# A change to a kernel

A Trainium2 kernel in Tile for eight cores. Each change is traced through the code before it is run; then its result is given, and at the end why.

## The inputs

From the reference program:

~~~python
D_MODEL = 1024
BATCH = 1
SEQ = 1024
DEPTH = 1
DEC_BATCH = 1
DEC_SEQ = 1024
PAST_LEN = 128
GRID_W = 64
MIX_WIDTH = D_MODEL
MLSTM_WIDTH = MIX_WIDTH // 2
MLSTM_HEADS = 4
MLSTM_HEAD_DIM = MLSTM_WIDTH // MLSTM_HEADS
MLSTM_CHUNK = 128
NA_WIDTH = MIX_WIDTH - MLSTM_WIDTH
NA_HEAD_DIM = 64
NA_HEADS = NA_WIDTH // NA_HEAD_DIM
NA_MAX_KH = 8
NA_KW = 16
N_GATE_COLS = 2 * 2 * MLSTM_HEADS
IN_SPLITS = (MLSTM_WIDTH, MLSTM_WIDTH, MLSTM_WIDTH, MLSTM_WIDTH, N_GATE_COLS, NA_WIDTH, NA_WIDTH, NA_WIDTH)
IN_COLS = sum(IN_SPLITS)
IN_SPLIT_POINTS = tuple(int(s) for s in np.cumsum(IN_SPLITS)[:-1])
N_EXPERTS = 16
EC_CAPACITY_FACTOR = 2
D_EXPERT = D_MODEL
N_MOD = 6
RMS_EPS = 1e-6
kernel_name = "hymba_mlstm_natten_ec_encoder"
_drawn_inputs = setup_float32
def setup_float32(seed: int = 0) -> dict:
    key = jax.random.key(0)
    ks = jax.random.split(key, 24)
    nrm = lambda k, shape, s: jax.random.normal(k, shape, jnp.float32) * s
    gain = lambda k, shape: 1.0 + 0.05 * jax.random.normal(k, shape, jnp.float32)
    b_i = nrm(ks[10], (DEPTH, 2, MLSTM_HEADS), 0.1)
    b_f = jnp.linspace(3.0, 6.0, MLSTM_HEADS) + nrm(ks[11], (DEPTH, 2, MLSTM_HEADS), 0.1)
    return {
        'x_prompt': nrm(ks[0], (BATCH, SEQ, D_MODEL), 1.0),
        'x_sample': nrm(ks[1], (DEC_BATCH, DEC_SEQ, D_MODEL), 1.0),
        'c_prompt': nrm(ks[2], (BATCH, D_MODEL), 1.0),
        'c_sample': nrm(ks[3], (DEC_BATCH, D_MODEL), 1.0),
        'w_ada': nrm(ks[4], (DEPTH, D_MODEL, N_MOD * D_MODEL), 0.5 * D_MODEL ** -0.5),
        'b_ada': nrm(ks[5], (DEPTH, N_MOD * D_MODEL), 0.01),
        'g_pre_mix': gain(ks[6], (DEPTH, D_MODEL)),
        'g_post_mix': gain(ks[7], (DEPTH, D_MODEL)),
        'w_in': nrm(ks[8], (DEPTH, D_MODEL, IN_COLS), D_MODEL ** -0.5),
        'b_gates': jnp.stack([b_i, b_f], axis=2),
        'g_mlstm': gain(ks[12], (DEPTH, MLSTM_HEADS, MLSTM_HEAD_DIM)),
        'na_rel_bias': nrm(ks[13], (DEPTH, NA_HEADS, 2 * NA_MAX_KH - 1, 2 * NA_KW - 1), 0.1),
        'w_out': nrm(ks[14], (DEPTH, MIX_WIDTH, D_MODEL), MIX_WIDTH ** -0.5),
        'g_pre_ffn': gain(ks[15], (DEPTH, D_MODEL)),
        'g_post_ffn': gain(ks[16], (DEPTH, D_MODEL)),
        'w_router': nrm(ks[17], (DEPTH, D_MODEL, N_EXPERTS), D_MODEL ** -0.5),
        'w_expert_gate': nrm(ks[18], (DEPTH, N_EXPERTS, D_MODEL, D_EXPERT), D_MODEL ** -0.5),
        'w_expert_up': nrm(ks[19], (DEPTH, N_EXPERTS, D_MODEL, D_EXPERT), D_MODEL ** -0.5),
        'w_expert_down': nrm(ks[20], (DEPTH, N_EXPERTS, D_EXPERT, D_MODEL), D_EXPERT ** -0.5),
    }
def setup_float32(seed=0):
    import zlib
    import numpy as np
    out = dict(_drawn_inputs(seed))
    spreads = {}
    factors = {'g_post_ffn': 4.048}
    for name, (base, spread) in spreads.items():
        noise = np.random.default_rng([zlib.crc32(name.encode()), seed]).standard_normal(out[name].shape)
        drawn = base * np.exp(spread * noise) if base else spread * noise
        out[name] = __import__('jax').numpy.asarray(drawn.astype(out[name].dtype))
    for name, factor in factors.items():
        out[name] = (out[name] * factor).astype(out[name].dtype)
    return out
def setup_inputs():
    return {k: jnp.asarray(v).astype(jnp.bfloat16) for k, v in setup_float32(0).items()}
~~~

## The kernel

This version passes the check below. Parts that the changes do not touch are left out, as marked.

~~~python
import numpy as np
import concourse.bass as bass
import concourse.tile as tile
from concourse import mybir
from concourse.kernels.custom_comms.mesh import tile_mesh_allgather_device, tile_mesh_alltoall_device, tile_mesh_reducescatter_device
F32 = mybir.dt.float32
I32 = mybir.dt.int32
F16 = mybir.dt.float16
BF = mybir.dt.bfloat16
AF = mybir.ActivationFunctionType
ALU = mybir.AluOpType
AX = mybir.AxisListType
ALL8 = ("core_a", "core_b", "hbm")
GROUP = [list(range(8))]
EPS = 1e-6
# ... lines 16 to 27 left out
CB_ID, CB_J, CB_TU, CB_TL, CB_ON, CB_BLK = 0, 128, 256, 384, 512, 640
CB_IOTA1, CB_MF, CB_MB, CB_SEL4, CB_SELQ = 768, 896, 1024, 1152, 1280
CB_J64 = 1792
CB_N = 1920
KW = 16 * 64 + 9 * 64
def _consts():
    import ml_dtypes
    p = np.arange(128)
    c = np.zeros((128, CB_N), np.float32)
    c[:, CB_ID : CB_ID + 128] = np.eye(128)
    c[:, CB_J : CB_J + 128] = np.eye(128)[::-1]
    c[p, CB_J64 + 64 * (p // 64) + 63 - p % 64] = 1.0
# ... lines 40 to 52 stand in the diff
    kc = np.arange(64)
    ok = (kc[None] >= cs[:, None]) & (kc[None] < cs[:, None] + 16)
    for x in range(16):
        for half in range(2):
            dr = x - half
            if 0 <= dr <= 14:
                m[64 * half : 64 * half + 64, x * 64 : x * 64 + 64] = np.where(ok, 0.0, NEG)
    for i in range(9):
        for half in range(2):
# ... lines 62 to 69 stand in the diff
        ids[r, :, 1] = r // 4
        ids[r, :, 2 + r % 4] = 1
        ids[r, :, 8 + 2 * r] = 1
        ids[r, :, 24 + 2 * r + 1] = 1
    return c.astype(ml_dtypes.bfloat16), m.astype(ml_dtypes.bfloat16), f, ids, np.arange(1024).astype(np.float16)[None], (p + 1).astype(np.float32)[:, None]
def kernel(tc, ins, outs):
    nc = tc.nc
    V, S, G, T, SY = nc.vector, nc.scalar, nc.gpsimd, nc.tensor, nc.sync
# ... lines 78 to 85 left out
    hid = pid % 4
    import contextlib
    st = contextlib.ExitStack()
    with st:
        P = st.enter_context(tc.sbuf_pool(name="persist", bufs=1))
        def big(dt=F32):
            return PB.tile([128, 1024], dt, name="big", tag="big")
        def small(shape, dt=F32):
            return PS.tile(shape, dt, name="small", tag="small")
# ... lines 95 to 97 left out
        cb = P.tile([128, CB_N], BF, name="cb")
        cf = P.tile([128, 8], I32, name="cf")
        slot1 = P.tile([128, 1], F32, name="slot1")
        iotat = P.tile([128, 1024], F16, name="iotat")
        ids = P.tile([128, 40], F32, name="ids")
        S.preload_act_table_set("natural_log_exp_and_others")
        eps = P.tile([128, 1], F32, name="eps")
        V.memset(eps[:], EPS)
        def rsqrt_mean(dst, ssq, n, scale):
            S.activation(out=dst, in_=ssq, func=AF.Ln, scale=scale, bias=eps[:, 0:1])
            S.activation(out=dst, in_=dst, func=AF.Exp, scale=-0.5)
        att_st = contextlib.ExitStack()
        ATT = att_st.enter_context(tc.sbuf_pool(name="att", bufs=1))
# ... lines 111 to 113 left out
        def sm(shape, dt=F32):
            return PA.tile(shape, dt, name="sm", tag="sm", bufs=3)
        c2 = P.tile([128, 2], BF, name="c2")
        SY.dma_start(out=c2[:, 0:1], in_=ins["c_prompt"][0, :].rearrange("(p o) -> p o", o=1))
        SY.dma_start(out=c2[:, 1:2], in_=ins["c_sample"][0, :].rearrange("(p o) -> p o", o=1))
        wada = P.tile([128, 6144], BF, name="wada", tag="W2")
        SY.dma_start(out=wada[:, 0:2048], in_=ins["w_ada"][0, :, 0:2048])
        SY.dma_start(out=cb[:], in_=cb_d[:])
        rows = P.tile([80, 128], BF, name="rows")
        G.dma_start(out=rows[0:48, :], in_=ins["b_ada"][0, :].rearrange("(j c) -> j c", c=128))
        for i, n in enumerate(("g_pre_mix", "g_post_mix", "g_pre_ffn", "g_post_ffn")):
            G.dma_start(out=rows[48 + 8 * i : 56 + 8 * i, :], in_=ins[n][0, :].rearrange("(j c) -> j c", c=128))
        G.dma_start(out=ids[:], in_=ids_d[bass.ds(pid, 1), :, :].rearrange("a p f -> (a p) f"))
# ... lines 127 to 131 left out
        xs = P.tile([128, 8, 1024], BF, name="xs", tag="W5")
# ... lines 133 to 147 left out
        def load_win(*names):
            for nme in names:
                c0, src, w = parts[nme]
                SY.dma_start(out=win[:, :, c0 : c0 + w], in_=src)
        id16 = P.tile([128, 128], F16, name="id16")
        V.tensor_copy(out=id16[:], in_=cb[:, CB_ID : CB_ID + 128])
        idb = cb[:, CB_ID : CB_ID + 128]
        cs = P.tile([128, 2], F32, name="cs")
        S.activation(out=cs[:], in_=c2[:], func=AF.Exp, scale=-1.0)
        V.tensor_scalar(out=cs[:], in0=cs[:], scalar1=1.0, scalar2=None, op0=ALU.add)
        V.reciprocal(out=cs[:], in_=cs[:])
        V.tensor_tensor(out=cs[:], in0=cs[:], in1=c2[:], op=ALU.mult)
        ch = P.tile([128, 4], F16, name="ch")
        V.tensor_copy(out=ch[:, 0:2], in_=cs[:])
        V.tensor_tensor(out=ch[:, 2:4], in0=cs[:], in1=ch[:, 0:2], op=ALU.subtract)
        modp = P.tile([128, 48, 2], F32, name="modp")
# ... lines 164 to 166 left out
        def ada(j0, j1):
# ... lines 168 to 173 left out
            dst = modg[:, 16 * j0 : 16 * j1].rearrange("p (a b) -> p a b", a=8)
            tile_mesh_allgather_device(tc, dst, modp[:, j0:j1, :].rearrange("p a b -> p (a b)"), "R p f -> S p R f", replica_groups=GROUP, stream="ada")
            return dst
        def ada_sum(j0, j1, dst):
            V.tensor_reduce(out=modT[:, j0:j1, :].rearrange("p a b -> p (a b)"), in_=dst.rearrange("p r f -> p f r"), axis=AX.X, op=ALU.add)
            V.tensor_tensor(out=modT[:, j0:j1, :], in0=modT[:, j0:j1, :], in1=vt[:, j0:j1].unsqueeze(2).to_broadcast([128, j1 - j0, 2]), op=ALU.add)
# ... lines 180 to 182 left out
        junk = P.tile([128, 1024], BF, name="junk")
        junk2 = ATT.tile([128, 1024], BF, name="junk2", tag="hm")
        dg = ATT.tile([128, 8, 128], F16, name="dg")
        hT = P.tile([128, 8, 1024], F16, name="hT", tag="W3")
# ... lines 187 to 189 left out
        def squares(hf):
            for t in range(4 * hf, 4 * hf + 4):
                if t % 2 == 0:
                    S.activation(out=junk[:], in_=xs[:, t, :], func=AF.Square, accum_out=ssq[:, t : t + 1])
                else:
                    V.tensor_tensor_reduce(out=junk2[:], in0=xs[:, t, :], in1=xs[:, t, :], scale=1.0, scalar=0.0, op0=ALU.mult, op1=ALU.add, accum_out=ssq[:, t : t + 1])
            h4 = slice(4 * hf, 4 * hf + 4)
            rsqrt_mean(rstd[:, h4], ssq[:, h4], 4, 1.0 / 1024)
        def diags(hf):
            for t in range(4 * hf, 4 * hf + 4):
                V.tensor_scalar(out=dg[:, t, :], in0=id16[:], scalar1=rstd[:, t : t + 1], scalar2=None, op0=ALU.mult)
        def transposes(hf):
            for kt in range(8):
                ph = bigA() if kt % 2 else sm([128, 512])
                for t in range(4):
                    tt_ = 4 * hf + t
                    T.matmul(ph[:, t * 128 : (t + 1) * 128], lhsT=xs[:, tt_, kt * 128 : (kt + 1) * 128], rhs=dg[:, tt_, :], start=True, stop=True)
                dst = hT[:, kt, hf * 512 : hf * 512 + 512]
                if kt % 2:
# ... lines 209 to 216 stand in the diff
        tab = ATT.tile([128, 2, KW], BF, name="tab")
        for hd in range(2):
            for half in range(2):
                r0 = 17 * hd + 1 - half
                SY.dma_start(
                    out=tab[64 * half : 64 * half + 64, hd, 0:1024].rearrange("p (x k) -> p x k", x=16),
                    in_=bass.AP(padd[:].tensor, r0 * 127, [[1, 64], [127, 16], [1, 64]]),
                )
        ey0 = P.tile([128, 2400], F32, name="ey0", tag="EY")
        mk = ey0[:, 768 : 768 + KW // 2].bitcast(BF)
        SY.dma_start(out=mk, in_=mk_d[:])
        bg = P.tile([128, 16], BF, name="bg")
        G.dma_start(out=bg[:], in_=ins["b_gates"].rearrange("a b c d -> a (b c d)").to_broadcast([128, 16]))
        gm = P.tile([128, 1], BF, name="gm")
        G.dma_start(out=gm[:], in_=ins["g_mlstm"][0, 0, :].rearrange("(p o) -> p o", o=1))
        load_win("km", "qm")
        SY.dma_start(out=wada[:, 2048:6144], in_=ins["w_ada"][0, :, 2048:6144])
        SY.dma_start(out=cf[:], in_=cf_d[:])
        SY.dma_start(out=slot1[:], in_=sl_d[:])
# ... lines 236 to 242 stand in the diff
        W = [None] * 6
        wout = P.tile([128, 8, 1024], BF, name="wout", tag="W5")
        SY.dma_start(out=wout[:], in_=ins["w_out"][0, :, :].rearrange("(kt p) f -> p kt f", p=128))
        xt = P.tile([128, 2, 1024], BF, name="xt", tag="xt")
        for s, n in enumerate(("x_prompt", "x_sample")):
            SY.dma_start(out=xt[:, s, :], in_=ins[n][0, bass.ds(pid * 128, 128), :])
        wr16 = P.tile([128, 8, 16], BF, name="wr16")
        SY.dma_start(out=wr16[:], in_=ins["w_router"][0, :, :].rearrange("(kt p) e -> p kt e", p=128))
        wr32 = P.tile([128, 8, 16], F32, name="wr32")
        load_w(0)
        pv = sm([128, 80], BF)
        T.transpose(pv[:], rows[:], idb[0:80, 0:80])
        V.tensor_copy(out=vt[:], in_=pv[:])
# ... lines 256 to 259 left out
        V.tensor_scalar(out=sel[:], in0=modT[:, 0:16, 0], scalar1=ids[:, 0:1], scalar2=None, op0=ALU.mult)
        V.scalar_tensor_tensor(out=sel[:], in0=modT[:, 0:16, 1], scalar=ids[:, 1:2], in1=sel[:], op0=ALU.mult, op1=ALU.add)
        V.scalar_tensor_tensor(out=A1[:], in0=sel[:, 8:16], scalar=1.0, in1=vt[:, 48:56], op0=ALU.add, op1=ALU.mult)
        transposes(0)
        cf32 = P.tile([128, 768], F32, name="cf32")
# ... lines 265 to 271 stand in the diff
            pj = bigA()
            for h2 in range(2):
                T.matmul(pj[:, h2 * 512 : (h2 + 1) * 512], lhsT=cb[:, CB_J64 : CB_J64 + 128], rhs=tab[:, hd, h2 * 512 : (h2 + 1) * 512], start=True, stop=True)
            V.tensor_tensor(out=tab[:, hd, 1024:1600], in0=pj[:, 192:768], in1=mk[:, 1024:1600], op=ALU.add)
            V.tensor_tensor(out=tab[:, hd, 0:1024], in0=pj[:], in1=mk[:, 0:1024], op=ALU.add)
        wk = P.tile([128, 4096], F32, name="wk", tag="W1")
        qm = ATT.tile([128, 1024], F16, name="qm")
        km = ATT.tile([128, 1024], F16, name="km")
        qn = ATT.tile([128, 2, 1024], F16, name="qn")
        kn = ATT.tile([128, 1024], F16, name="kn")
        G.memset(qn[64:128, 0, :], 0.0)
        G.memset(qn[0:64, 1, :], 0.0)
        def tproj(nme, h2):
            c0 = parts[nme][0]
            pt = sm([128, 512])
            for kt in range(8):
                T.matmul(pt[:], lhsT=win[:, kt, c0 : c0 + 128], rhs=hT[:, kt, h2 * 512 : (h2 + 1) * 512], start=(kt == 0), stop=(kt == 7))
            cs_ = slice(h2 * 512, (h2 + 1) * 512)
            if nme == "qm":
                S.activation(out=qm[:, cs_], in_=pt[:], func=AF.Copy, scale=128.0**-0.5)
            elif nme == "km":
                S.copy(out=km[:, cs_], in_=pt[:])
            elif nme == "qn":
                V.tensor_scalar(out=qn[0:64, 0, cs_], in0=pt[0:64, :], scalar1=0.125, scalar2=None, op0=ALU.mult)
                S.activation(out=qn[64:128, 1, cs_], in_=pt[64:128, :], func=AF.Copy, scale=0.125)
            else:
                (S.copy if h2 else V.tensor_copy)(out=kn[:, cs_], in_=pt[:])
        vv2 = ATT.tile([128, 8, 258], F16, name="vv2")
        vm = vv2[:, :, 0:129]
        vn = vv2[:, :, 129:257]
        G.memset(vv2[:, :, 128:129], 1.0)
        sg = wk[:, 3072:4096].rearrange("p (a b) -> p a b", a=8)
        graw = ATT.tile([128, 8, 16], F32, name="graw")
        def tokmajor(t):
            pt = sm([128, 400])
# ... lines 307 to 330 left out
        box = {}
# ... lines 332 to 374 left out
        def gate4p():
            pf = sm([128, 2, 8])
# ... lines 377 to 380 left out
            V.tensor_tensor(out=flr[:], in0=box["pf"][:], in1=bc[:], op=ALU.subtract)
# ... lines 382 to 392 left out
        def sig2():
# ... lines 394 to 396 left out
        def mk_E():
            box["E"] = P.tile([128, 2, 9216], F16, name="E", tag="EY")
        def ediag(d):
            E = box["E"]
            msk = cb[:, (CB_MF, CB_MB)[d] : (CB_MF, CB_MB)[d] + 128]
# ... lines 402 to 405 left out
        def eoff(a):
            E = box["E"]
            for d in range(2):
                lo, hi = ((a + 1) * 128, 1024) if d == 0 else (0, a * 128)
# ... lines 410 to 412 left out
        def mscore(a):
            E = box["E"]
            for h2 in range(2):
                ps = sm([128, 512])
                T.matmul(ps[:], lhsT=km[:, a * 128 : (a + 1) * 128], rhs=qm[:, h2 * 512 : (h2 + 1) * 512], start=True, stop=True)
                for d in range(2):
                    lo, hi = (a * 128, 1024) if d == 0 else (0, (a + 1) * 128)
                    lo, hi = max(lo, h2 * 512), min(hi, h2 * 512 + 512)
# ... lines 421 to 424 left out
        def mpv(b):
            E = box["E"]
# ... lines 427 to 439 left out
        mix = P.tile([128, 2, 1024], F16, name="mix", tag="mix")
# ... lines 441 to 458 left out
        def na2(i):
            p, mx, w0, nk = nst[i]
            pt = sm([128, 640], F16)
            for kb in range((nk + 127) // 128):
                w = min(128, nk - kb * 128)
                T.transpose(pt[0:w, kb * 128 : (kb + 1) * 128], p[:, kb * 128 : kb * 128 + w], id16[:])
            pT = ATT.tile([128, 640], F16, name="pT", bufs=2)
            ev = S.copy if i % 2 else V.tensor_copy
            ev(out=pT[:, 0:512], in_=pt[:, 0:512])
            if nk > 512:
                ev(out=pT[0:64, 512:640], in_=pt[0:64, 512:640])
            V.reciprocal(out=mx[:, 2:3], in_=mx[:, 1:2])
            nst[i] = (pT, mx, w0, nk)
        def na3(i):
# ... lines 473 to 475 left out
            for kb in range(nb):
                w = min(128, nk - kb * 128)
                T.matmul(po4[:, pr % 4, hd, :], lhsT=pT[0:w, kb * 128 : (kb + 1) * 128], rhs=vn[0:w, w0 // 2 + kb, hd * 64 : hd * 64 + 64], start=(kb == 0), stop=(kb == nb - 1))
            if hd == 0:
                box["hn"] = ATT.tile([128, 128], F16, name="hn", bufs=2)
            hn = box["hn"]
            V.tensor_scalar(out=hn[:, hd * 64 : hd * 64 + 64], in0=po4[:, pr % 4, hd, :], scalar1=mx[:, 2:3], scalar2=None, op0=ALU.mult)
            nst[i] = hn
        def na4(i):
            pr, hd = its[i]
            if hd == 0:
                return
            px = sm([128, 128], F16)
            T.transpose(px[:], nst[i][:], id16[:])
            V.tensor_copy(out=mix[:, 1, pr * 128 : (pr + 1) * 128], in_=px[:])
        def lw34():
# ... lines 492 to 498 stand in the diff
        vv = P.tile([128, 4, 2, 8], F32, name="vv")
        vvh = P.tile([128, 64], F16, name="vvh")
# ... lines 501 to 506 stand in the diff
            for s in range(2):
                V.tensor_tensor(out=vv[:, 0, s, :], in0=modT[:, 16:24, s], in1=vt[:, 56:64], op=ALU.mult)
                V.scalar_tensor_tensor(out=vv[:, 1, s, :], in0=modT[:, 32:40, s], scalar=1.0, in1=vt[:, 64:72], op0=ALU.add, op1=ALU.mult)
                V.tensor_copy(out=vv[:, 2, s, :], in_=modT[:, 24:32, s])
                V.tensor_tensor(out=vv[:, 3, s, :], in0=modT[:, 40:48, s], in1=vt[:, 72:80], op=ALU.mult)
            V.tensor_copy(out=vvh[:], in_=vv[:].rearrange("p a b c -> p (a b c)"))
            for s in range(2):
                G.tensor_tensor(out=wrA[:, s, :, :], in0=wr32[:], in1=vv[:, 1, s, :].unsqueeze(2).to_broadcast([128, 8, 16]), op=ALU.mult)
        def ada_d():
            pv2 = sm([64, 128], F16)
# ... lines 517 to 527 stand in the diff
            tokmajor(t)
        transposes(1)
        for t in range(4, 8):
            tokmajor(t)
        gate1()
# ... lines 533 to 547 left out
        tproj("qm", 0)
        ada_b()
        lw2()
        mk_E()
        tproj("qm", 1)
# ... lines 553 to 559 stand in the diff
        nbg = len(bgq)
        done = 0
        for i in range(19):
            if i < 16:
                na1(i)
# ... lines 565 to 578 left out
        rcv = P.tile([128, 2, 8, 128], F16, name="rcv", tag="rcv")
        tile_mesh_alltoall_device(tc, rcv[:, 1, :, :], mix[:, 1, :], "R p (S t) -> S p R t", replica_groups=GROUP, stream="na")
# ... lines 581 to 583 left out
        rsqrt_mean(rsm[:], sqm[:], 8, 1.0 / 128)
        gm32 = ATT.tile([128, 1], F32, name="gm32")
        V.tensor_copy(out=gm32[:], in_=gm[:])
        hb = ATT.tile([128, 8, 128], F16, name="hb", tag="dg")
        for hf in range(2):
            px = sm([128, 512], F16)
            for b in range(4 * hf, 4 * hf + 4):
                V.scalar_tensor_tensor(out=hb[:, b, :], in0=hm[:, b, :], scalar=rsm[:, b : b + 1], in1=sg[:, b, :], op0=ALU.mult, op1=ALU.mult)
                T.transpose(px[:, b % 4 * 128 : (b % 4 + 1) * 128], hb[:, b, :], id16[:])
            V.tensor_scalar(out=mix[:, 0, hf * 512 : hf * 512 + 512], in0=px[:], scalar1=gm32[:, 0:1], scalar2=None, op0=ALU.mult)
        tile_mesh_alltoall_device(tc, rcv[:, 0, :, :], mix[:, 0, :], "R p (S t) -> S p R t", replica_groups=GROUP, stream="ml")
        att_st.close()
        PB = st.enter_context(tc.psum_pool(name="psb", bufs=3))
# ... lines 597 to 625 stand in the diff
            S.activation(out=junk[:], in_=x1[:, s, :], func=AF.Square, accum_out=q2[:, s, 2:3])
            rsqrt_mean(q2[:, s, 3:4], q2[:, s, 2:3], 1, 1.0 / 1024)
            h2t = TOK.tile([128, 1024], F32, name="h2t", tag="h2t")
            V.tensor_copy(out=h2t[:, 0:512], in_=pt[:, 0:512])
            S.copy(out=h2t[:, 512:1024], in_=pt[:, 512:1024])
# ... lines 631 to 700 stand in the diff
        def xtrans(q):
            px = small([128, 1024], BF)
            for kt in range(8):
                T.transpose(px[:, kt * 128 : (kt + 1) * 128], xgs[q][:, kt * 128 : (kt + 1) * 128], idb)
            xTs[q] = TOK.tile([128, 8, 128], BF, name="xT", tag="xT", bufs=2)
            xv = xTs[q][:].rearrange("p a b -> p (a b)")
            V.tensor_copy(out=xv[:, 0:512], in_=px[:, 0:512])
            S.copy(out=xv[:, 512:1024], in_=px[:, 512:1024])
# ... lines 709 to 725 stand in the diff
            for kt in range(8):
                T.transpose(px[:, kt * 128 : (kt + 1) * 128], hids[q][:, kt * 128 : (kt + 1) * 128], idb)
            hTs[q] = TOK.tile([128, 8, 128], BF, name="hT2", tag="hT2", bufs=2)
            hv = hTs[q][:].rearrange("p a b -> p (a b)")
            V.tensor_copy(out=hv[:, 0:512], in_=px[:, 0:512])
            S.copy(out=hv[:, 512:1024], in_=px[:, 512:1024])
        yes = [None] * 4
# ... lines 733 to 742 stand in the diff
                    T.matmul(pd[:, h2 * 512 : (h2 + 1) * 512], lhsT=hTs[q][:, ft, :], rhs=W[3 * e + 2][:, ft, h2 * 512 : (h2 + 1) * 512], start=(ft == 0), stop=(ft == 7))
                if h2:
# ... lines 745 to 815 stand in the diff
~~~

## The check

Each version is built for the chip and then run in the instruction-level simulator with its race detector on. The run must end, and the outputs must be finite and agree with the reference within bounds. A version can fail by a data race, a semaphore race, a deadlock, NaN or inf, wrong values, a read of memory that it has not written, or a refusal by the build. The simulator fills memory that was never written with NaN and refuses most reads of bytes that still belong to an earlier tile. Tile gives a tile its slot at its first write; tiles of one tag take their slots in the order in which the code first writes them, while other ready work may be reordered; a deadlock over slots is found when the kernel is built.

## Change 1, to the kernel above

~~~diff
--- before.py
+++ after.py
@@ -40,13 +40,13 @@
     c[:, CB_TU : CB_TU + 128] = p[:, None] <= p[None]
     c[:, CB_TL : CB_TL + 128] = p[:, None] >= p[None]
     c[:, CB_ON : CB_ON + 128] = 1.0
-    c[:, CB_BLK : CB_BLK + 128] = (p[:, None] // 32) == (p[None] // 32)
+    c[:, CB_BLK : CB_BLK + 128] = (p[:, None] // 64) == (p[None] // 64)
     c[:, CB_IOTA1 : CB_IOTA1 + 128] = p[None] + 1
     c[:, CB_MF : CB_MF + 128] = np.where(p[:, None] <= p[None], 0.0, NEG)
     c[:, CB_MB : CB_MB + 128] = np.where(p[:, None] >= p[None], 0.0, NEG)
-    for q in range(4):
-        c[q, CB_SEL4 + 32 * q : CB_SEL4 + 32 * q + 32] = 1.0
-        c[32 * q, CB_SELQ + 128 * q : CB_SELQ + 128 * q + 128] = 1.0
+    for q in range(2):
+        c[q, CB_SEL4 + 64 * q : CB_SEL4 + 64 * q + 64] = 1.0
+        c[64 * q, CB_SELQ + 128 * q : CB_SELQ + 128 * q + 128] = 1.0
     m = np.full((128, KW), NEG, np.float32)
     cols = np.arange(64)
     cs = np.clip(cols - 8, 0, 48)
@@ -62,8 +62,8 @@
             if (half == 0 and i < 8) or (half == 1 and i >= 1):
                 m[64 * half : 64 * half + 64, 1024 + i * 64 : 1024 + i * 64 + 64] = np.where(ok, 0.0, NEG)
     f = np.zeros((128, 8), np.int32)
-    for k in range(6):
-        f[:, k] = (p % 32) << (25 - 5 * k)
+    for k in range(5):
+        f[:, k] = (p % 64) << (24 - 6 * k)
     ids = np.zeros((8, 128, 40), np.float32)
     for r in range(8):
         ids[r, :, 0] = 1 - r // 4
@@ -209,8 +209,8 @@
                     V.tensor_scalar(out=dst, in0=ph[:, 0:512], scalar1=A1[:, kt : kt + 1], scalar2=B1[:, kt : kt + 1], op0=ALU.mult, op1=ALU.add)
                 else:
                     S.activation(out=dst, in_=ph[:], func=AF.Identity, scale=A1[:, kt : kt + 1], bias=B1[:, kt : kt + 1])
+        V.tensor_copy(out=xs[:, 4, 0:1], in_=modp[:, 0, 0:1])
         squares(0)
-        V.tensor_copy(out=xs[:, 4, 0:1], in_=modp[:, 0, 0:1])
         load_x(4, 8)
         load_win("g", "vm", "vn", "o", "kn", "qn")
         SY.dma_start(out=padd[:], in_=padt[:])
@@ -236,7 +236,8 @@
         SY.dma_start(out=iotat[:], in_=io_d[:].to_broadcast([128, 1024]))
         we = [ins["w_expert_gate"], ins["w_expert_up"], ins["w_expert_down"]]
         def load_w(i):
-            W[i] = P.tile([128, 8, 1024], BF, name=f"w{i}", tag=f"W{i}")
+            if W[i] is None:
+                W[i] = P.tile([128, 8, 1024], BF, name=f"w{i}", tag=f"W{i}")
             src = we[i % 3][0, i // 3, :, :].rearrange("(kt p) f -> p kt f", p=128)
             for q in range(2):
                 SY.dma_start(out=W[i][:, q * 4 : q * 4 + 4, :], in_=src[:, q * 4 : q * 4 + 4, :])
@@ -265,7 +266,7 @@
         G.tensor_copy(out=cf32[:, 0:640], in_=cb[:, 0:640])
         G.tensor_copy(out=cf32[:, 640:768], in_=cb[:, CB_SEL4 : CB_SEL4 + 128])
         id32, j32, tu32, tl32, on32 = (cf32[:, i * 128 : (i + 1) * 128] for i in range(5))
-        sel4 = cf32[0:4, 640:768]
+        sel2 = cf32[0:2, 640:768]
         selq16 = P.tile([128, 512], F16, name="selq16")
         G.tensor_copy(out=selq16[:], in_=cb[:, CB_SELQ : CB_SELQ + 512])
         def tables(hd):
@@ -492,7 +493,6 @@
             load_w(3)
             load_w(4)
         def lw2():
-            load_w(2)
             V.tensor_copy(out=wr32[:], in_=wr16[:])
         def ada_b():
             box["mod_b"] = ada(16, 48)
@@ -501,6 +501,7 @@
         vvt = P.tile([64, 128], F16, name="vvt")
         wrA = P.tile([128, 2, 8, 16], F32, name="wrA")
         rb = P.tile([128, 2, 16], F32, name="rb")
+        rbs = P.tile([2, 16], F32, name="rbs")
         rowd = nc.dram_tensor("mod_rows", [64, 128], F16, kind="Internal")
         def ada_c():
             ada_sum(16, 48, box["mod_b"])
@@ -517,11 +518,19 @@
             T.transpose(pv2[:], vvh[:], id16[:])
             V.tensor_copy(out=vvt[:], in_=pv2[:])
             SY.dma_start(out=rowd[:], in_=vvt[:])
+            pr_ = sm([2, 16])
+            for kt in range(8):
+                T.matmul(pr_[:], lhsT=vv[:, 2, :, kt], rhs=wr32[:, kt, :], start=(kt == 0), stop=(kt == 7))
+            V.tensor_copy(out=rbs[:], in_=pr_[:])
+        def ada_e():
             pr_ = sm([128, 2, 16])
             for s in range(2):
-                for kt in range(8):
-                    T.matmul(pr_[:, s, :], lhsT=vv[:, 2, s, kt : kt + 1].to_broadcast([128, 128]), rhs=wr32[:, kt, :], start=(kt == 0), stop=(kt == 7))
+                T.matmul(pr_[:, s, :], lhsT=id32[0:2, s : s + 1].to_broadcast([2, 128]), rhs=rbs[:], start=True, stop=True)
             V.tensor_copy(out=rb[:], in_=pr_[:])
+            brow_t = P.tile([128, 8, 1024], F16, name="brow", tag="W2")
+            box["brow"] = brow_t
+            for a in range(0, 8, 2):
+                SY.dma_start(out=brow_t[:, a : a + 2, :], in_=bass.AP(rowd[:].tensor, a * 1024, [[0, 128], [1024, 2], [1, 1024]]))
         import functools
         pt_ = functools.partial
         for t in range(4):
@@ -553,7 +562,7 @@
         lw34()
         bgq = (
             [pt_(gate6, 0, 0), pt_(gate6, 0, 1), pt_(ediag, 0), pt_(gate6, 1, 0), pt_(eoff, 0), pt_(gate6, 1, 1), pt_(ediag, 1), pt_(eoff, 1)]
-            + [pt_(mscore, 0), pt_(eoff, 2), pt_(mscore, 1), pt_(eoff, 3), pt_(mscore, 2), pt_(eoff, 4), pt_(mscore, 3), ada_c, pt_(eoff, 5), pt_(mscore, 4), pt_(eoff, 6), pt_(mscore, 5), ada_d, pt_(eoff, 7), pt_(mscore, 6), sig2, pt_(mscore, 7)]
+            + [pt_(mscore, 0), pt_(eoff, 2), pt_(mscore, 1), pt_(eoff, 3), pt_(mscore, 2), pt_(eoff, 4), pt_(mscore, 3), ada_c, pt_(eoff, 5), pt_(mscore, 4), pt_(eoff, 6), pt_(mscore, 5), ada_d, pt_(eoff, 7), pt_(mscore, 6), ada_e, sig2, pt_(mscore, 7)]
             + [pt_(mpv, b) for b in range(8)]
         )
         tail = []
@@ -597,29 +606,31 @@
         PS = st.enter_context(tc.psum_pool(name="pss", bufs=2))
         TOK = st.enter_context(tc.sbuf_pool(name="tok", bufs=1, reuse_waits="tile"))
         EY = P.tile([128, 9216], F32, name="EY2", tag="EY")
-        brow = EY[:, 0:4096].bitcast(F16).rearrange("p (a b) -> p a b", a=8)
-        for a in range(0, 8, 2):
-            SY.dma_start(out=brow[:, a : a + 2, :], in_=bass.AP(rowd[:].tensor, a * 1024, [[0, 128], [1024, 2], [1, 1024]]))
-        load_w(1)
+        brow = box["brow"]
+        W[2] = EY[:, 0:4096].bitcast(BF).rearrange("p (a b) -> p a b", a=8)
+        yp0 = EY[:, 4096:8192].bitcast(BF).rearrange("p (a b) -> p a b", a=8)
+        silt = EY[:, 8192:9216]
         x1 = TOK.tile([128, 2, 1024], F32, name="x1")
         h2b = TOK.tile([128, 2, 1056], BF, name="h2b", tag="h2b")
-        aff = TOK.tile([128, 16, 2], F32, name="aff")
+        aff = TOK.tile([128, 2, 16], F32, name="aff")
         h2d = [nc.dram_tensor(f"h2d{s}", [1024, 1056], BF, kind="Internal") for s in range(2)]
         q2 = TOK.tile([128, 2, 4], F32, name="q2")
         lm = TOK.tile([128, 2, 4], F32, name="lm")
+        aft = TOK.tile([16, 2, 128], F32, name="aft")
         pts = [big(), big()]
         for g in (1, 0):
             for s in range(2):
                 for h2 in range(2):
                     for r in range(4):
                         T.matmul(pts[s][:, h2 * 512 : (h2 + 1) * 512], lhsT=rcv[:, g, s * 4 + r, :], rhs=wout[:, g * 4 + r, h2 * 512 : (h2 + 1) * 512], start=(g == 1 and r == 0), stop=(g == 0 and r == 3))
-        for s in range(2):
+        def tok1(s):
             S.activation(out=junk[:], in_=pts[s][:], func=AF.Square, accum_out=q2[:, s, 0:1])
             rsqrt_mean(q2[:, s, 1:2], q2[:, s, 0:1], 1, 1.0 / 1024)
-            V.scalar_tensor_tensor(out=x1[:, s, :], in0=pts[s][:], scalar=q2[:, s, 1:2], in1=brow[:, s, :], op0=ALU.mult, op1=ALU.mult)
-            V.tensor_tensor(out=x1[:, s, :], in0=x1[:, s, :], in1=xt[:, s, :], op=ALU.add)
-        pls = []
-        for s in range(2):
+            for h in range(2):
+                hs = slice(h * 512, h * 512 + 512)
+                V.scalar_tensor_tensor(out=x1[:, s, hs], in0=pts[s][:, hs], scalar=q2[:, s, 1:2], in1=brow[:, s, hs], op0=ALU.mult, op1=ALU.mult)
+                V.tensor_tensor(out=x1[:, s, hs], in0=x1[:, s, hs], in1=xt[:, s, hs], op=ALU.add)
+        def tok2(s):
             pt = big()
             for kt in range(8):
                 T.transpose(pt[:, kt * 128 : (kt + 1) * 128], x1[:, s, kt * 128 : (kt + 1) * 128], id32)
@@ -631,70 +642,72 @@
             pl = small([128, 16])
             for kt in range(8):
                 T.matmul(pl[:], lhsT=h2t[:, kt * 128 : (kt + 1) * 128], rhs=wrA[:, s, kt, :], start=(kt == 0), stop=(kt == 7))
-            pls.append(pl)
-            if s == 0:
-                V.scalar_tensor_tensor(out=h2b[:, s, 0:1024], in0=x1[:, s, :], scalar=q2[:, s, 3:4], in1=brow[:, 2 + s, :], op0=ALU.mult, op1=ALU.mult)
-                G.tensor_tensor(out=h2b[:, s, 0:1024], in0=h2b[:, s, 0:1024], in1=brow[:, 4 + s, :], op=ALU.add)
-            V.scalar_tensor_tensor(out=aff[:, :, s], in0=pls[s][:], scalar=q2[:, s, 3:4], in1=rb[:, s, :], op0=ALU.mult, op1=ALU.add)
-            V.tensor_reduce(out=lm[:, s, 0:1], in_=aff[:, :, s], axis=AX.X, op=ALU.max, negate=True)
-            S.activation(out=aff[:, :, s], in_=aff[:, :, s], func=AF.Exp, bias=lm[:, s, 0:1], accum_out=lm[:, s, 1:2])
+            box["pl"] = pl
+        def tok3(s):
+            pl = box["pl"]
+            V.scalar_tensor_tensor(out=aff[:, s, :], in0=pl[:], scalar=q2[:, s, 3:4], in1=rb[:, s, :], op0=ALU.mult, op1=ALU.add)
+            V.tensor_reduce(out=lm[:, s, 0:1], in_=aff[:, s, :], axis=AX.X, op=ALU.max, negate=True)
+            S.activation(out=aff[:, s, :], in_=aff[:, s, :], func=AF.Exp, bias=lm[:, s, 0:1], accum_out=lm[:, s, 1:2])
             V.reciprocal(out=lm[:, s, 2:3], in_=lm[:, s, 1:2])
-            V.tensor_scalar(out=aff[:, :, s], in0=aff[:, :, s], scalar1=lm[:, s, 2:3], scalar2=None, op0=ALU.mult)
-            V.tensor_copy(out=h2b[:, s, 1024:1040], in_=aff[:, :, s])
-            V.tensor_tensor(out=h2b[:, s, 1040:1056], in0=aff[:, :, s], in1=h2b[:, s, 1024:1040], op=ALU.subtract)
-        pa = small([32, 128])
-        T.transpose(pa[:], aff[:].rearrange("p e s -> p (e s)"), id32)
-        aft = TOK.tile([32, 128], F32, name="aft")
-        V.tensor_copy(out=aft[:], in_=pa[:])
-        arow = P.tile([4, 8, 128], F32, name="arow", tag="mix")
-        tile_mesh_alltoall_device(tc, arow[:], aft[:], "R (S q) t -> S q R t", replica_groups=GROUP, stream="aff")
-        tile_mesh_allgather_device(tc, h2d[0][:], h2b[:, 0, :], "R p f -> S (R p) f", replica_groups=GROUP, stream="h0")
-        s = 1
-        V.scalar_tensor_tensor(out=h2b[:, s, 0:1024], in0=x1[:, s, :], scalar=q2[:, s, 3:4], in1=brow[:, 2 + s, :], op0=ALU.mult, op1=ALU.mult)
-        V.tensor_tensor(out=h2b[:, s, 0:1024], in0=h2b[:, s, 0:1024], in1=brow[:, 4 + s, :], op=ALU.add)
-        tile_mesh_allgather_device(tc, h2d[1][:], h2b[:, 1, :], "R p f -> S (R p) f", replica_groups=GROUP, stream="h1")
-        load_w(5)
-        X = P.tile([128, 1024], F32, name="X", tag="rcv")
-        pt = big()
-        for h2 in range(2):
-            T.matmul(pt[:, h2 * 512 : (h2 + 1) * 512], lhsT=sel4, rhs=arow[:].rearrange("q r t -> q (r t)")[:, h2 * 512 : (h2 + 1) * 512], start=True, stop=True)
-        V.tensor_copy(out=X[:, 0:512], in_=pt[:, 0:512])
-        S.copy(out=X[:, 512:1024], in_=pt[:, 512:1024])
-        lo = TOK.tile([128, 1], I32, name="lo")
-        dig = TOK.tile([128, 1], I32, name="dig")
-        thr = TOK.tile([128, 1], I32, name="thr")
-        cnt = TOK.tile([128, 1], F32, name="cnt")
-        ind = TOK.tile([128, 1], BF, name="ind")
+            V.tensor_scalar(out=aff[:, s, :], in0=aff[:, s, :], scalar1=lm[:, s, 2:3], scalar2=None, op0=ALU.mult)
+            pa = small([16, 128])
+            T.transpose(pa[:], aff[:, s, :], id32)
+            V.tensor_copy(out=aft[:, s, :], in_=pa[:])
+            ar = P.tile([2, 8, 128], F32, name="arow", tag="mix") if s == 0 else TOK.tile([2, 8, 128], F32, name="arow1", tag="h2t")
+            tile_mesh_alltoall_device(tc, ar[:], aft[:, s, :], "R (S q) t -> S q R t", replica_groups=GROUP, stream=f"aff{s}")
+            box["arow", s] = ar
+        def tok4(s):
+            V.tensor_copy(out=h2b[:, s, 1024:1040], in_=aff[:, s, :])
+            V.tensor_tensor(out=h2b[:, s, 1040:1056], in0=aff[:, s, :], in1=h2b[:, s, 1024:1040], op=ALU.subtract)
+            V.scalar_tensor_tensor(out=h2b[:, s, 0:1024], in0=x1[:, s, :], scalar=q2[:, s, 3:4], in1=brow[:, 2 + s, :], op0=ALU.mult, op1=ALU.mult)
+            V.tensor_tensor(out=h2b[:, s, 0:1024], in0=h2b[:, s, 0:1024], in1=brow[:, 4 + s, :], op=ALU.add)
+            tile_mesh_allgather_device(tc, h2d[s][:], h2b[:, s, :], "R p f -> S (R p) f", replica_groups=GROUP, stream=f"h{s}")
+        lo = TOK.tile([128, 2], I32, name="lo")
+        dig = TOK.tile([128, 2], I32, name="dig")
+        thr = TOK.tile([128, 2], I32, name="thr")
+        cnt = TOK.tile([128, 2], F32, name="cnt")
+        ind = TOK.tile([128, 2], BF, name="ind")
         cmpj = TOK.tile([128, 1024], BF, name="cmpj", tag="cmpj")
-        for k in range(6):
-            th = cf[:, 0:1] if k == 0 else thr[:, 0:1]
-            V.tensor_scalar(out=cmpj[:], in0=X[:], scalar1=th.bitcast(F32), scalar2=0.0, op0=ALU.is_ge, op1=ALU.add, accum_out=cnt[:, 0:1])
-            V.tensor_scalar(out=ind[:], in0=cnt[:], scalar1=127.5, scalar2=None, op0=ALU.is_ge)
-            pc = small([128, 1])
-            T.matmul(pc[:], lhsT=cb[:, CB_BLK : CB_BLK + 128], rhs=ind[:], start=True, stop=True)
-            dst = lo if k == 0 else dig
-            V.tensor_scalar(out=dst[:], in0=pc[:], scalar1=-1.0, scalar2=float(1 << (25 - 5 * k)), op0=ALU.add, op1=ALU.mult)
-            if k:
-                V.tensor_tensor(out=lo[:], in0=lo[:], in1=dig[:], op=ALU.bitwise_or)
-            if k < 5:
-                V.tensor_tensor(out=thr[:], in0=lo[:], in1=cf[:, k + 1 : k + 2], op=ALU.bitwise_or)
-        msk = TOK.tile([128, 1024], F16, name="msk", tag="msk")
-        V.tensor_scalar(out=msk[:], in0=X[:], scalar1=lo[:, 0:1].bitcast(F32), scalar2=None, op0=ALU.is_ge)
-        pos = TOK.tile([128, 1024], F16, name="pos", tag="cmpj")
-        V.tensor_tensor_scan(out=pos[:], data0=msk[:], data1=msk[:], initial=0.0, op0=ALU.add, op1=ALU.max)
         idx = TOK.tile([128, 4], F32, name="idx")
         idi = TOK.tile([128, 4], I32, name="idi")
-        xgs = [None] * 4
-        pposs = {}
+        Xs, poss, xgs = [None] * 2, [None] * 2, [None] * 4
+        def s_x(s):
+            Xs[s] = P.tile([128, 1024], F32, name="X", tag="rcv") if s == 0 else EY[:, 4096:5120]
+            pt = big()
+            for h2 in range(2):
+                T.matmul(pt[:, h2 * 512 : (h2 + 1) * 512], lhsT=sel2, rhs=box["arow", s][:].rearrange("q r t -> q (r t)")[:, h2 * 512 : (h2 + 1) * 512], start=True, stop=True)
+            V.tensor_copy(out=Xs[s][:, 0:512], in_=pt[:, 0:512])
+            S.copy(out=Xs[s][:, 512:1024], in_=pt[:, 512:1024])
+        def s_a(s, k):
+            th = cf[:, 0:1] if k == 0 else thr[:, s : s + 1]
+            V.tensor_scalar(out=cmpj[:], in0=Xs[s][:], scalar1=th.bitcast(F32), scalar2=0.0, op0=ALU.is_ge, op1=ALU.add, accum_out=cnt[:, s : s + 1])
+            V.tensor_scalar(out=ind[:, s : s + 1], in0=cnt[:, s : s + 1], scalar1=127.5, scalar2=None, op0=ALU.is_ge)
+            pc = small([128, 1])
+            T.matmul(pc[:], lhsT=cb[:, CB_BLK : CB_BLK + 128], rhs=ind[:, s : s + 1], start=True, stop=True)
+            box["pc", s] = pc
+        def s_b(s, k):
+            dst = lo if k == 0 else dig
+            V.tensor_scalar(out=dst[:, s : s + 1], in0=box["pc", s][:], scalar1=-1.0, scalar2=float(1 << (24 - 6 * k)), op0=ALU.add, op1=ALU.mult)
+            if k:
+                V.tensor_tensor(out=lo[:, s : s + 1], in0=lo[:, s : s + 1], in1=dig[:, s : s + 1], op=ALU.bitwise_or)
+            if k < 4:
+                V.tensor_tensor(out=thr[:, s : s + 1], in0=lo[:, s : s + 1], in1=cf[:, k + 1 : k + 2], op=ALU.bitwise_or)
+        def s_m(s):
+            msk = TOK.tile([128, 1024], F16, name="msk", tag="msk")
+            V.tensor_scalar(out=msk[:], in0=Xs[s][:], scalar1=lo[:, s : s + 1].bitcast(F32), scalar2=None, op0=ALU.is_ge)
+            poss[s] = TOK.tile([128, 1024], F16, name="pos", tag="pos")
+            V.tensor_tensor_scan(out=poss[s][:], data0=msk[:], data1=msk[:], initial=0.0, op0=ALU.add, op1=ALU.max)
         def slots(q):
-            pp_ = big()
+            s, e = q % 2, q // 2
             for h2 in range(2):
-                T.matmul(pp_[:, h2 * 512 : (h2 + 1) * 512], lhsT=selq16[:, q * 128 : (q + 1) * 128], rhs=pos[:, h2 * 512 : (h2 + 1) * 512], start=True, stop=True)
-            V.tensor_scalar(out=junk[:], in0=pp_[:], scalar1=slot1[:, 0:1], scalar2=0.0, op0=ALU.is_lt, op1=ALU.add, accum_out=idx[:, q : q + 1])
+                pp_ = small([128, 512])
+                T.matmul(pp_[:], lhsT=selq16[:, e * 128 : (e + 1) * 128], rhs=poss[s][:, h2 * 512 : (h2 + 1) * 512], start=True, stop=True)
+                V.tensor_scalar(out=junk[:, 0:512], in0=pp_[:], scalar1=slot1[:, 0:1], scalar2=0.0, op0=ALU.is_lt, op1=ALU.add, accum_out=idh[:, q, h2 : h2 + 1])
+            V.tensor_tensor(out=idx[:, q : q + 1], in0=idh[:, q, 0:1], in1=idh[:, q, 1:2], op=ALU.add)
             V.tensor_copy(out=idi[:, q : q + 1], in_=idx[:, q : q + 1])
-        def gather(q):
             xgs[q] = TOK.tile([128, 1056], BF, name="xg", tag="xg", bufs=2)
-            G.indirect_dma_start(out=xgs[q][:], out_offset=None, in_=h2d[q % 2][:], in_offset=bass.IndirectOffsetOnAxis(ap=idi[:, q : q + 1], axis=0))
+            G.indirect_dma_start(out=xgs[q][:], out_offset=None, in_=h2d[s][:], in_offset=bass.IndirectOffsetOnAxis(ap=idi[:, q : q + 1], axis=0))
+        idh = TOK.tile([128, 4, 2], F32, name="idh")
         gate = TOK.tile([128, 4], F32, name="gate")
         gj = TOK.tile([128, 2, 16], F32, name="gj")
         xTs = [None] * 4
@@ -709,17 +722,19 @@
             e = q // 2
             V.tensor_tensor_reduce(out=gj[:], in0=xgs[q][:, 1024:1056].rearrange("p (a b) -> p a b", a=2), in1=ids[:, 8 + 16 * e : 24 + 16 * e].unsqueeze(1).to_broadcast([128, 2, 16]), scale=1.0, scalar=0.0, op0=ALU.mult, op1=ALU.add, accum_out=gate[:, q : q + 1])
         hids = [None] * 4
-        silt = EY[:, 8192:9216]
-        def gateup(q):
-            e = q // 2
-            pg, pu_ = big(), big()
-            for m, ps_ in ((0, pg), (1, pu_)):
-                for kt in range(8):
-                    for h2 in range(2):
-                        T.matmul(ps_[:, h2 * 512 : (h2 + 1) * 512], lhsT=xTs[q][:, kt, :], rhs=W[3 * e + m][:, kt, h2 * 512 : (h2 + 1) * 512], start=(kt == 0), stop=(kt == 7))
-            S.activation(out=silt, in_=pg[:], func=AF.Silu)
-            hids[q] = TOK.tile([128, 1024], BF, name="hid", tag="hid", bufs=2)
-            V.tensor_tensor(out=hids[q][:], in0=silt, in1=pu_[:], op=ALU.mult)
+        gps = {}
+        def gu(q, m, kh):
+            if kh == 0:
+                gps[q, m] = big()
+            ps_ = gps[q, m]
+            for kt in range(4 * kh, 4 * kh + 4):
+                for h2 in range(2):
+                    T.matmul(ps_[:, h2 * 512 : (h2 + 1) * 512], lhsT=xTs[q][:, kt, :], rhs=W[3 * (q // 2) + m][:, kt, h2 * 512 : (h2 + 1) * 512], start=(kt == 0), stop=(kt == 7))
+            if kh == 1 and m == 0:
+                S.activation(out=silt, in_=ps_[:], func=AF.Silu)
+            if kh == 1 and m == 1:
+                hids[q] = TOK.tile([128, 1024], BF, name="hid", tag="hid", bufs=2)
+                V.tensor_tensor(out=hids[q][:], in0=silt, in1=ps_[:], op=ALU.mult)
         hTs = [None] * 4
         def htrans(q):
             px = small([128, 1024], BF)
@@ -733,10 +748,10 @@
         S2 = [None] * 4
         def down(q, halves=(0, 1)):
             e = q // 2
-            if yes[q] is None:
+            if yes[q] is None and 0 in halves:
                 yes[q] = TOK.tile([128, 1024], BF, name="ye", tag="ye", bufs=3)
-                S2[q] = TOK.tile([128, 1024], BF, name="S2", tag=("msk", "cmpj", "S2", "msk")[q])
-                G.tensor_scalar(out=S2[q][:], in0=iotat[:], scalar1=idx[:, q : q + 1], scalar2=None, op0=ALU.is_equal)
+                S2[q] = TOK.tile([128, 1024], BF, name="S2", tag=("S2a", "S2b", "S2", "S2c")[q])
+                V.tensor_scalar(out=S2[q][:], in0=iotat[:], scalar1=idx[:, q : q + 1], scalar2=None, op0=ALU.is_equal)
             pd = big()
             for h2 in halves:
                 for ft in range(8):
@@ -745,71 +760,140 @@
                     S.activation(out=yes[q][:, 512:1024], in_=pd[:, 512:1024], func=AF.Copy, scale=gate[:, q : q + 1])
                 else:
                     V.tensor_scalar(out=yes[q][:, 0:512], in0=pd[:, 0:512], scalar1=gate[:, q : q + 1], scalar2=None, op0=ALU.mult)
-        yps = [EY[:, 4096:8192].bitcast(BF).rearrange("p (a b) -> p a b", a=8), None]
-        def scatter(s, h2):
-            for c in range(8):
+        yps = [yp0, None]
+        def scatter(s, h2, c0=0, c1=8):
+            for c in range(c0, c1):
                 pt = small([128, 512])
                 for e in range(2):
                     q = 2 * e + s
                     T.matmul(pt[:], lhsT=S2[q][:, c * 128 : (c + 1) * 128], rhs=yes[q][:, h2 * 512 : (h2 + 1) * 512], start=(e == 0), stop=(e == 1))
-                (S.copy if c % 2 else V.tensor_copy)(out=yps[s][:, c, h2 * 512 : (h2 + 1) * 512], in_=pt[:])
-        yts = [None, None]
-        def combine(s, h2):
-            if yts[0] is None:
-                yt2 = P.tile([128, 2, 1024], BF, name="yt2", tag="mix")
-                yts[0], yts[1] = yt2[:, 0, :], yt2[:, 1, :]
-            tile_mesh_reducescatter_device(tc, yts[s][:, h2 * 512 : (h2 + 1) * 512], yps[s][:, :, h2 * 512 : (h2 + 1) * 512], "R p S f -> S p f", replica_groups=GROUP)
-        outd = [nc.dram_tensor(f"outd{s}", [1024, 1024], BF, kind="Internal") for s in range(2)]
-        def final(s):
-            yt = yts[s]
-            qq = TOK.tile([128, 4], F32, name="qq", bufs=2)
-            S.activation(out=junk[:], in_=yt, func=AF.Square, accum_out=qq[:, 0:1])
-            V.tensor_scalar(out=qq[:, 1:2], in0=qq[:, 0:1], scalar1=1.0 / 1024, scalar2=EPS, op0=ALU.mult, op1=ALU.add)
-            G.tensor_tensor(out=qq[:, 1:2], in0=qq[:, 1:2], in1=mhalf[:], op=ALU.pow)
+                (S.copy if c % 2 else V.tensor_copy)(out=yps[s][:, c, h2 * 512 : (h2 + 1) * 512] if s == 0 else yps[1][:, h2, c, :], in_=pt[:])
+        yt = P.tile([128, 1024], BF, name="yt", tag="mix")
+        def combine0():
+            tile_mesh_reducescatter_device(tc, yt[:], yp0, "R p S f -> S p f", replica_groups=GROUP)
+        ob = P.tile([128, 2, 1024], BF, name="ob", tag="xt")
+        mhalf = P.tile([128, 1], F32, name="mhalf")
+        G.memset(mhalf[:], -0.5)
+        qq = TOK.tile([128, 2, 4], F32, name="qq")
+        def final0a():
+            S.activation(out=junk[:], in_=yt[:], func=AF.Square, accum_out=qq[:, 0, 0:1])
+            V.tensor_scalar(out=qq[:, 0, 1:2], in0=qq[:, 0, 0:1], scalar1=1.0 / 1024, scalar2=EPS, op0=ALU.mult, op1=ALU.add)
+            G.tensor_tensor(out=qq[:, 0, 1:2], in0=qq[:, 0, 1:2], in1=mhalf[:], op=ALU.pow)
+        def final0b():
             yf = TOK.tile([128, 1024], F32, name="yf", tag="h2t")
-            V.scalar_tensor_tensor(out=yf[:], in0=yt, scalar=qq[:, 1:2], in1=brow[:, 6 + s, :], op0=ALU.mult, op1=ALU.mult)
-            if s == 0:
-                box["ob"] = P.tile([128, 2, 1024], BF, name="ob", tag="xt")
-            ob = box["ob"][:, s, :]
-            V.tensor_tensor(out=ob, in0=yf[:], in1=x1[:, s, :], op=ALU.add)
-            tile_mesh_allgather_device(tc, outd[s][:], ob, "R p f -> S (R p) f", replica_groups=GROUP, stream=f"o{s}")
-            SY.dma_start(out=outs[s][0, :, :], in_=outd[s][:])
-        mhalf = P.tile([128, 1], F32, name="mhalf")
-        V.memset(mhalf[:], -0.5)
-        for q in (0, 2):
-            slots(q)
-            gather(q)
+            V.scalar_tensor_tensor(out=yf[:], in0=yt[:], scalar=qq[:, 0, 1:2], in1=brow[:, 6, :], op0=ALU.mult, op1=ALU.mult)
+            V.tensor_tensor(out=ob[:, 0, :], in0=yf[:], in1=x1[:, 0, :], op=ALU.add)
+            tile_mesh_allgather_device(tc, yp0, ob[:, 0, :], "R p f -> S p R f", replica_groups=GROUP, stream="o0")
+            for h in range(2):
+                SY.dma_start(out=outs[0][0, h * 512 : h * 512 + 512, :].rearrange("(r p) f -> p r f", p=128), in_=yp0[:, h * 4 : h * 4 + 4, :])
+        yr = {}
+        def combine1(h2):
+            if h2 == 0:
+                yr[0] = P.tile([128, 2, 8, 512], BF, name="yr1", tag="W1")
+                yr[1] = P.tile([128, 2, 8, 512], BF, name="og1", tag="W3")
+            tile_mesh_alltoall_device(tc, yr[0][:, h2, :, :], yps[1][:, h2, :, :], "R p S f -> S p R f", replica_groups=GROUP, stream=f"y{h2}")
+        def sum1(h2):
+            if h2 == 0:
+                box["pf"] = big()
+            pf_ = box["pf"][:, h2 * 512 : h2 * 512 + 512]
+            for r in range(8):
+                T.matmul(pf_, lhsT=idb, rhs=yr[0][:, h2, r, :], start=(r == 0), stop=(r == 7))
+            S.activation(out=junk[:, 0:512], in_=pf_, func=AF.Square, accum_out=qq[:, 1, h2 : h2 + 1])
+        def final1():
+            V.tensor_tensor(out=qq[:, 1, 2:3], in0=qq[:, 1, 0:1], in1=qq[:, 1, 1:2], op=ALU.add)
+            rsqrt_mean(qq[:, 1, 3:4], qq[:, 1, 2:3], 1, 1.0 / 1024)
+            yf = TOK.tile([128, 1024], F32, name="yf", tag="h2t")
+            for h2 in range(2):
+                hs = slice(h2 * 512, h2 * 512 + 512)
+                V.scalar_tensor_tensor(out=yf[:, hs], in0=box["pf"][:, hs], scalar=qq[:, 1, 3:4], in1=brow[:, 7, hs], op0=ALU.mult, op1=ALU.mult)
+                V.tensor_tensor(out=ob[:, 1, hs], in0=yf[:, hs], in1=x1[:, 1, hs], op=ALU.add)
+                tile_mesh_allgather_device(tc, yr[1][:, h2, :, :], ob[:, 1, hs], "R p f -> S p R f", replica_groups=GROUP, stream=f"p{h2}")
+            for h2 in range(2):
+                hs = slice(h2 * 512, h2 * 512 + 512)
+                SY.dma_start(out=outs[1][0, :, hs].rearrange("(r p) f -> p r f", p=128), in_=yr[1][:, h2, :, :])
+        tok1(0)
+        tok1(1)
+        W[1] = P.tile([128, 8, 1024], BF, name="w1", tag="W1")
+        V.tensor_copy(out=W[1][:, 0, 0:1], in_=x1[:, 0, 0:1])
+        load_w(1)
+        tok2(0)
+        tok3(0)
+        tok2(1)
+        tok4(0)
+        W[5] = P.tile([128, 8, 1024], BF, name="w5", tag="W5")
+        V.tensor_copy(out=W[5][:, 0, 0:1], in_=x1[:, 0, 0:1])
+        V.tensor_copy(out=W[2][:, 0, 0:1], in_=x1[:, 0, 0:1])
+        load_w(2)
+        s_x(0)
+        s_a(0, 0)
+        tok3(1)
+        s_b(0, 0)
+        s_a(0, 1)
+        tok4(1)
+        load_w(5)
+        s_b(0, 1)
+        for k in range(2, 5):
+            s_a(0, k)
+            s_b(0, k)
+        s_m(0)
+        slots(0)
+        slots(2)
+        s_x(1)
+        xtrans(0)
+        s_a(1, 0)
+        gu(0, 0, 0)
+        s_b(1, 0)
+        xtrans(2)
+        s_a(1, 1)
+        gu(0, 0, 1)
+        s_b(1, 1)
+        s_a(1, 2)
+        gu(0, 1, 0)
+        s_b(1, 2)
+        s_a(1, 3)
+        gu(0, 1, 1)
+        s_b(1, 3)
+        s_a(1, 4)
+        gu(2, 0, 0)
+        s_b(1, 4)
+        s_m(1)
+        gu(2, 0, 1)
+        htrans(0)
+        gu(2, 1, 0)
         slots(1)
+        gu(2, 1, 1)
+        down(0)
         slots(3)
-        xtrans(0)
-        gateup(0)
-        xtrans(2)
-        gather(1)
-        gateup(2)
-        gather(3)
-        htrans(0)
-        down(0)
+        htrans(2)
         xtrans(1)
-        htrans(2)
         down(2)
+        xtrans(3)
         scatter(0, 0)
         scatter(0, 1)
-        combine(0, 0)
-        combine(0, 1)
-        gateup(1)
-        xtrans(3)
-        gateup(3)
-        yps[1] = P.tile([128, 8, 1024], BF, name="yp1", tag="W0")
+        combine0()
+        gu(1, 0, 0)
+        gu(1, 0, 1)
+        gu(1, 1, 0)
+        gu(1, 1, 1)
+        gu(3, 0, 0)
+        gu(3, 0, 1)
+        final0a()
         htrans(1)
-        final(0)
+        gu(3, 1, 0)
+        gu(3, 1, 1)
+        final0b()
+        yps[1] = P.tile([128, 2, 8, 512], BF, name="yp1", tag="W0")
+        S.preload_act_table_set("natural_log_exp_and_others")
         down(1, (0,))
         htrans(3)
         down(3, (0,))
         scatter(1, 0)
-        combine(1, 0)
+        combine1(0)
         down(1, (1,))
         down(3, (1,))
         scatter(1, 1)
-        combine(1, 1)
-        final(1)
+        combine1(1)
+        sum1(0)
+        sum1(1)
+        final1()
         man.close()
~~~

### Trace

1. The hunks, in order.
- Constants: `CB_BLK` groups go from 32 to 64 rows. `CB_SEL4` and `CB_SELQ` go from four to two rows. The digits in `f` go from six of 5 bits to five of 6 bits.
- The dummy write to `xs[:, 4, 0:1]` moves ahead of `squares(0)`.
- `load_w` keeps a preset `W[i]`. `sel4` becomes `sel2`.
- `lw2` loses `load_w(2)`.
- `rbs` and `ada_e` are new. `brow` becomes a P tile of tag W2.
- Tail: `W[2]`, `yp0`, `silt` and later `Xs[1]` are views of EY2. The token and search phases are split per `s`. `pos`, `S2a`, `S2b` and `S2c` are new TOK tags.
- `gateup` becomes `gu`, in halves. The final stages use an alltoall with PE sums for s=1 and a reduce-scatter for s=0. The schedule is rewritten.

2. Digit search. Shifts are 24, 18, 12, 6, 0. At k=0 the largest threshold is 63<<24 = 0x3F000000. At k=1 it is at most 0x3FFC0000, which is finite. An affinity of at most 1.0 is 0x3F800000, below 2^30, so 30 bits cover it. Digit 0 always counts 1024 elements, so the block sum is at least 1 and the `-1.0` gives the digit. The product 63·2^24 is exact in fp32. The last pass, k=4, uses `cf[:, 4]`, and `f` fills columns 0 to 4. The values close.

3. Selectors. `sel2 = cf32[0:2, 640:768]` with `arow` [2, 1024] gives row q on partitions 64q to 64q+63. `selq16[:, e * 128 ...]` has its ones in row 64e alone, so `slots` broadcasts expert e's `pos`. The old row q was 2e+s; the new `"R (S q) t"` over 16 rows gives q=e. It matches `e = q // 2`.

4. `ada_e`. Does `rbs` equal the old `pr_`? `vv[:, 2, :, kt]` is [128, 2], so the output is [2, 16] summed over kt. Next, `id32[0:2, s : s + 1].to_broadcast([2, 128])` picks row s for 128 outputs. `rbs` is written in `ada_d`, which is ahead of `ada_e` in `bgq`. The two `start=True` matmuls use disjoint columns and neither accumulates later; the Trainium skill (PSUM) says that bits are cleared, not data. This closes.

5. `brow`. Tag W2 goes from `wada` to `brow`. The last printed call that can use `wada` is `ada_b`, before `bgq`. `rowd` is written in `ada_d` ahead of the read in `ada_e`, and Tile orders the two. No w2 tile remains on that tag, because `W[2]` is a view of EY2, preset before `load_w(2)`. The size is 8·1024·2 = 16384 bytes, as w2 had.

6. EY2 ranges, in fp32 columns: `W[2]` 0–4095, `yp0` 4096–8191, `silt` 8192–9215. `Xs[1]` is 4096–5119. Its last reader is `s_m(1)`, in the code before `scatter(0, 0)`, so one tile's dependences order them. `yp0` as a gather destination in `final0b` follows its read by `combine0`. `silt` is rewritten by `gu(2,0,1)` after its read in `gu(0,1,1)`. Clean.

7. PSUM. `big` takes 3×2 banks and `small` takes 2, for 8 in all. First writes of `small` run pl0, pa0, pl1, pc00, pa1, pc01. pa1 needs pl1 free, and pl1 is read at the top of `tok3(1)`, before pa1. pa1 is read in `tok3(1)` and pc00 in `s_b(0, 0)`, both before pc01. In the middle, `xtrans(2)` stands between `s_b(1, 0)` and `s_a(1, 1)` with no pc held. At the end `box["pf"]` is one `big`, with the `pd` tiles already evacuated. No cycle.

8. SBUF rings. `xg` holds two: `slots(1)` follows `xtrans(0)`, and `slots(3)` follows `xtrans(2)`, which also reads the gate columns. `xT`: `xtrans(1)` follows `gu(0,1,1)`, and `xtrans(3)` follows `gu(2,1,1)`. `hT2`: `htrans(1)` follows `down(0)`, and `htrans(3)` follows `down(2)`. `ye` has 3: the fourth follows `scatter(0, 1)`. `h2t` runs h2t0, h2t1, arow1, yf, yf, each read before the next write. Closed.

9. Big tags. W0 goes to `yp1` after `gu(1,0,1)`. W1 goes wk, w1, `yr1`, with w1 last read in `gu(1,1,1)`. W3 goes to `og1` after `gu(3,0,1)`. W5 goes xs, wout, w5, with wout read by the `pts` matmuls. How the mesh helpers announce a free destination is not printed.

10. Space, since TOK grew. Removed sharing: S2 used `("msk", "cmpj", "S2", "msk")` and `pos` used `cmpj`. New own tags are `pos`, `S2a`, `S2b`, `S2c` at 2048 bytes each, +8192. `aft` goes from 512 to 1024 bytes.

11. P in bytes per partition, printed tiles only. W0 to W5: 6·16384 = 98304. EY 36864, giving 135168. cb 3840, iotat 2048, junk 2048, giving 143104. xt, mix, rcv at 4096 each, giving 155392. cf32 3072 and selq16 1024, giving 159488. wrA 1024, wr32 512, wr16 256, modp 384, rows 256, id16 256, vv 256, vvh 128, vvt 256, rb 128, ids 160, rbs 64, giving 163168. Nine small tiles at 32 add 288: 163456.

12. TOK new. x1 8192, h2b 4224, xg 4224, h2t 4096, xT 4096, hid 4096, hT2 4096, ye 6144, giving 39168. cmpj, msk, pos and four S2 tags, 7·2048 = 14336, giving 53504. aft 1024, aff 128, gj 128, and twelve small tiles at 32, giving 55168. The total is 218624. Both pools are open together, since P lives in `st` and TOK is entered while it is open.

13. Limit. The Trainium skill (SBUF) gives 224 KiB active less 16 KiB of descriptor scratch, about 208 KiB = 212992. The excess is 5632 bytes without any tile from the lines left out. The same count for the earlier version is 163392 + 46464 = 209856, which lies under about 208 KiB by about 3,000, so the count agrees with a passing build. Could a saving offset it? EY, W0 to W5, mix, rcv and xt keep their sizes, and ATT is closed before TOK. No printed line returns the 8 KiB. `modg` is not printed; if it is a P tile of 3072 bytes, the earlier version would also stand at about the limit, which leaves some doubt about the exact bound.

14. New operands. `S2` on VectorE is SBUF to SBUF. `sum1` uses bf16 operands with a 512-column fp32 output, one bank. The GpSimd `pow` reads SBUF only. All are legal.

15. Weighing. Data flow, slot order and values close. The fault that stands is SBUF space: un-sharing S2 and `pos` puts P plus TOK 5632 bytes over 208 KiB, met when the kernel is built. The forecast is a refusal for lack of space. The remaining chance of a pass lies in a larger builder limit.

Verdict before the run: the build refuses it (chance of passing: 42 in 100).

### Result

The version was refused by the build.

~~~text
ValueError: Not enough space for pool "tok" with 53.875 kb per partition, max_allocated=0 in MemoryType.SB. There was 47.375 kb per partition left
Pool allocated at kernel.py:695
~~~

## Trying a fix

Step 13 found this fault. The message's 53.875 kb for pool "tok" is step 12's 55168 bytes; 47.375 kb is 48512 bytes, a shortage of 6656. Old S2 tags return only 6144; giving q=2 the finished `pos` slot returns 8192.

~~~diff
--- before.py
+++ after.py
@@ -751,5 +751,5 @@
             if yes[q] is None and 0 in halves:
                 yes[q] = TOK.tile([128, 1024], BF, name="ye", tag="ye", bufs=3)
-                S2[q] = TOK.tile([128, 1024], BF, name="S2", tag=("S2a", "S2b", "S2", "S2c")[q])
+                S2[q] = TOK.tile([128, 1024], BF, name="S2", tag=("msk", "cmpj", "pos", "msk")[q])
                 V.tensor_scalar(out=S2[q][:], in0=iotat[:], scalar1=idx[:, q : q + 1], scalar2=None, op0=ALU.is_equal)
             pd = big()
~~~

TOK falls to 46976 bytes, 45.875 kb, leaving 1536 spare. `down(0)` follows both masks, `down(2)` follows `slots(3)`, `down(1)` follows the last `cmpj` use, and `down(3)` follows `scatter(0, 1)`, so no slot waits on later code. The added waits point backwards. The remaining risk is a fault the refusal hid, chiefly in the new mesh calls whose helpers are not printed. Chance of passing: 77 in 100.

The patched version passed the check.

The run confirms that the pool now fits and that the slot order builds; nothing was run on a chip. The patch cures the fault. It gives up the separate `S2` tags: `S2[2]` now waits for the reads of `poss[1]` in `slots(3)`, and `S2[3]` for those of `S2[0]` in `scatter(0, 1)`. Swapping `cmpj` and `pos` between q=1 and q=2 gives the same total.

## Why change 1 failed

The rule is Tile's: a tag takes `bufs` slots of its largest tile, and a pool needs the sum of its tags beside the pools still open, here `P`. About 208 KiB in all is the Trainium skill's figure (SBUF). Before the change, sharing protected these lines: `pos` borrowed `cmpj`, and every `S2` tile but q=2's borrowed `msk` or `cmpj`, so `TOK` needed 46464 bytes. The change gave `pos` and those `S2` tiles four tags of their own, 8192 bytes, and doubled `aft`, 512 bytes, which makes 55168. `P` grew only by `rbs`, 64 bytes, so the earlier pool fitted.

On a chip. The build refuses this version, so no program exists and nothing reaches a chip.

The trace in hindsight. The forecast was right, and steps 10 to 13 decided it. One sentence of step 2 is too broad: digit 0 counts all 1024 elements only at k=0. From k=1 its threshold is `lo`, which at least 128 elements already reached, so the block sum is still at least 1 and the step's conclusion stands.

Step 13's excess of 5632 was stated without tiles from left-out lines; the true shortage is 1024 bytes larger. With a limit of 212992, `P` holds 164480 against the 163456 counted, so 1024 bytes are likely in lines not printed.

On that limit a `modg` of 3072 bytes in `P` would not fit in those 1024. The message gives only the space left, not the limit or the size of `P`, so it does not settle the exact bound.

Step 9 left the mesh helpers' handling of a free destination open. The refusal does not test it, but the patched version keeps those calls and passes.

To carry over. When a change ends the sharing of pool tags, or adds or enlarges tiles, add up the pool tag by tag, slots times largest tile, and set it against what the pools open at the same time leave of the 208 KiB.
